# A change to a kernel

A Trainium2 kernel in Tile. Each change is traced through the code before it is run; then its result is given, and at the end why.

## The inputs

From the reference program:

~~~python
D_MODEL = 1024
BATCH = 1
SEQ = 1024
DEPTH = 2
DEC_BATCH = 8
DEC_SEQ = 8
PAST_LEN = 8192
PAGE_SIZE = 128
N_MIXERS = 2
CONV_WIDTH = 3
D_CONV = D_MODEL
N_HEADS = 8
QK_NOPE = 128
QK_ROPE = 64
QK_HEAD = QK_NOPE + QK_ROPE
V_HEAD = 128
KV_LORA = D_MODEL // 4
Q_LORA = 3 * D_MODEL // 8
D_MLA = N_HEADS * V_HEAD
ROPE_THETA = 10000.0
N_MEM = 256
MEM_HEADS = 4
MEM_HEAD_DIM = 128
D_MEM = MEM_HEADS * MEM_HEAD_DIM
D_BRANCH_CONV = D_CONV + D_MEM
D_BRANCH_MLA = D_MLA + D_MEM
CONV_SPLITS = [D_CONV, 2 * D_CONV, 3 * D_CONV, 3 * D_CONV + D_MEM]
MLA_SPLITS = [Q_LORA, Q_LORA + KV_LORA, Q_LORA + KV_LORA + QK_ROPE, Q_LORA + KV_LORA + QK_ROPE + D_MEM]
EPS = 1e-6
SM_SCALE = QK_HEAD ** -0.5
MEM_SCALE = MEM_HEAD_DIM ** -0.5
Q_BLOCK = 128
KV_BLOCK_PAGES_MAX = 16
kernel_name = 'hybrid_shortconv_mla_memory_step'
~~~

The reference program's inputs, by name, type and shape:

~~~text
x_prompt: float32 [1, 1024, 1024]
x_sample: float32 [8, 8, 1024]
mem_prompt: float32 [1, 256, 1024]
state_conv: float32 [8, 2, 1024]
cache_ckv: float32 [640, 128, 256]
cache_kpe: float32 [640, 128, 64]
cache_kscale: float32 [640, 128, 8]
cache_mem_k: float32 [2, 8, 256, 4, 128]
cache_mem_v: float32 [2, 8, 256, 4, 128]
page_table: int32 [8, 64]
conv_norm_g: float32 [1024]
conv_w_in: float32 [1024, 5120]
conv_w: float32 [3, 1024]
conv_w_out: float32 [1536, 1024]
mla_norm_g: float32 [1024]
mla_w_in: float32 [1024, 2752]
mla_q_lora_g: float32 [384]
mla_w_uq: float32 [384, 1536]
mla_ckv_g: float32 [256]
mla_w_uk: float32 [256, 8, 128]
mla_w_uv: float32 [256, 8, 128]
mla_q_g: float32 [192]
mla_k_g: float32 [192]
mla_w_out: float32 [1536, 1024]
mem_norm_g: float32 [2, 1024]
mem_w_kv: float32 [2, 1024, 1024]
mem_q_g: float32 [2, 128]
mem_k_g: float32 [2, 128]
~~~

## The kernel

This version passes the check below. Parts that the changes do not touch are left out, as marked.

~~~python
import numpy as np
MANUAL = False
import concourse.bass as bass
from concourse import mybir
F = mybir.dt.float32
R = mybir.dt.float32r
I32 = mybir.dt.int32
BF = mybir.dt.bfloat16
PSUM = bass.MemoryType.PSUM
DRAM = bass.MemoryType.DRAM
AF = mybir.ActivationFunctionType
ALU = mybir.AluOpType
# ... lines 13 to 15 left out
NP = 1024
NS = 64
NT = NP + NS
DB = 8
DS = 8
NPG = 64
NPOOL = 640
# ... lines 23 to 29 left out
MLAG = 2
# ... lines 31 to 46 left out
KL = list(range(6, 12)) + list(range(6))
NATB = 4
RECB = 2
# ... lines 50 to 71 left out
        self.p0, self.np, self.sample, self.chunks, self.side = p0, np_, sample, chunks, side
        self.T = np_ + (NS if sample else 0)
        self.tiles = [(128 * i, 128) for i in range(np_ // 128)] + ([(np_, NS)] if sample else [])
# ... lines 75 to 80 left out
def build(nc, tc, I, O):
    A, V, G, T, S = nc.scalar, nc.vector, nc.gpsimd, nc.tensor, nc.sync
    def pool(name, bufs=1, side=None, space=None):
# ... lines 84 to 91 left out
    class Pools:
        def __init__(self, side=None):
            self.open, self.side = [], side
        def new(self, name, bufs=1):
# ... lines 96 to 101 left out
        def close(self, n=None):
            n = len(self.open) if n is None else n
            for _ in range(n):
                self.open.pop().__exit__(None, None, None)
    base = Pools()
    NB = {"v": V, "g": G}[NBE]
# ... lines 108 to 116 left out
    def pst(tag, name):
        return psx.tile([128, 512], F, tag=tag, name=name, bufs=2 if tag == "s" else 1)
    vec = pc.tile([128, NV], F, name="vec")
    S.dma_start(out=vec, in_=I["vec"])
    ident = pc.tile([128, 128], F, name="ident")
    ones = pc.tile([128, 128], F, name="ones")
    G.memset(ones, 1.0)
# ... lines 124 to 130 left out
    def consts():
        S.dma_start(out=ident, in_=I["ident"])
        S.dma_start(out=stc, in_=I["stc"])
        S.dma_start(out=rows, in_=I["rows"][:, 0:RMK].broadcast_to([128, RMK]))
        S.dma_start(out=cmask, in_=I["cmask"])
        G.tensor_copy(idb, ident)
        G.tensor_copy(cmb, cmask)
        G.tensor_tensor(out=gq, in0=vcol(VGQ), in1=vcol(VGK), op=ALU.mult)
# ... lines 139 to 152 left out
    def split(h, l, src, he="a", le="v"):
        if he == "a":
            A.activation(h, src, AF.Copy)
        else:
            V.tensor_copy(h, src)
        sub(V if le == "v" else G, l, src, h)
    def mm3(out, wh, wl, xh, xl, first, last):
        T.matmul(out, wh, xh, start=first, stop=False)
        T.matmul(out, wh, xl, start=False, stop=False)
        T.matmul(out, wl, xh, start=False, stop=last)
    cnt = [0]
    sm = {}
    def rsqrt_(p, out, v, shape):
        cnt[0] += 1
        t = p.tile(shape, F, tag="rsq", name=f"rsq{cnt[0]}")
        P = shape[0]
        t, out, v = t[0:P], out, v
        V.tensor_scalar(out=out.bitcast(I32), in0=v.bitcast(I32), scalar1=-0.5, scalar2=float(0x5F3759DF), op0=ALU.mult, op1=ALU.add)
        for _ in range(3):
# ... lines 172 to 174 left out
    def stat_r(p, sqs, tiles, n, tag, eps=EPS, keep=None):
        nt = len(tiles)
        ps = pst("x", "stat" + tag)
# ... lines 178 to 188 left out
    def bcast_tok(p, r, tiles, Tn, tag):
        out = []
        for b0 in range(0, len(tiles), 4):
            ts = tiles[b0:b0 + 4]
            ps = pst("s" if len(tiles) > 4 else "x", "bc" + tag)
# ... lines 194 to 200 left out
    def split_g(h, l, x, c):
        A.activation(h, x, AF.Copy, scale=vcol(c))
        V.scalar_tensor_tensor(out=l, in0=x, scalar=vcol(c), in1=h.bitcast(F), op0=ALU.mult, op1=ALU.subtract)
# ... lines 204 to 206 left out
    def norm_T(pt, x, gcol, tiles, Tn, xH, xL, tag, le="g", ae=None, load=None):
        acc = pt.tile([128, Tn], F, name="sqa" + tag, tag="sqa")
        A.activation(acc, x[:, 0, :], AF.Square)
        for k in range(1, 8):
# ... lines 211 to 213 left out
            if ae and SQB[k % 2] == "g":
                G.tensor_tensor(out=sq, in0=x[:, k, :], in1=x[:, k, :], op=ALU.mult)
# ... lines 216 to 220 left out
    def norm_T2(pt, xk, acc, gcol, tiles, Tn, xH, xL, tag, le="g"):
# ... lines 222 to 232 left out
    class Stream:
        def __init__(self, pr, ph, srcs, ncol, tag, le="g", he="a", bufs=2, rbufs=None):
            self.pr, self.ph, self.srcs, self.n, self.tag, self.le, self.he, self.bufs = pr, ph, srcs, ncol, tag, le, he, bufs
            self.rbufs = rbufs or bufs
            self.raw, self.hl = {}, {}
            self.nl = self.nsp = 0
        def load_part(self, j, n):
            if j == 0:
                self.raw[0] = self.pr.tile([128, self.n], F, name="wr" + self.tag, tag="wr", bufs=self.rbufs)
                self.nl = 1
            c = slice(j * self.n // n, (j + 1) * self.n // n)
            S.dma_start(out=self.raw[0][:, c], in_=self.srcs[0][:, c])
        def load_to(self, i):
            while self.nl <= min(i, len(self.srcs) - 1):
# ... lines 247 to 250 left out
                self.raw[self.nl] = t
                self.nl += 1
        def parts(self):
# ... lines 254 to 256 left out
            t = self.raw.pop(self.nsp)
# ... lines 258 to 266 left out
        def get(self, i):
            self.hl.pop(i - 1, None)
# ... lines 269 to 279 left out
    def mem_kv(side=None):
        P = Pools(side)
        pp = P.new("mkv")
        x = pp.tile([128, 8, 256], F, name="memx")
        ws = Stream(pp, pp, [I["memw"][l, u] for l in range(2) for u in range(4)], 2048, "m", *M_ENG, rbufs=MRB)
        warm = pp.tile([128, 2], F, name="warm")
        A.activation(warm, ones[:, 0:2], AF.Copy)
        for j in range(4):
            S.dma_start(out=x[:, 2 * j:2 * j + 2, :], in_=I["memT"][:, 2 * j:2 * j + 2, :])
# ... lines 289 to 309 left out
        for l in range(2):
            gk = pp.tile([128, 128], F, name="gk", tag="gk")
            S.dma_start(out=gk, in_=I["rows"][:, RMK + 128 * l:RMK + 128 * (l + 1)].broadcast_to([128, 128]))
# ... lines 313 to 315 left out
            for u in range(4):
                wh, wl = ws.get(4 * l + u)
                pss = [mmt() for _ in range(2)]
# ... lines 319 to 325 left out
                for m, ps in enumerate(pss):
                    if u < 2:
                        V.tensor_copy(kn[m][:, 2 * u:2 * u + 2, :], ps[:, 0:256].rearrange("p (h d) -> p h d", h=2))
                        for h in range(2):
                            sc = pp.tile([128, 128], F, name="kscr", tag="kscr")
                            A.activation(sc, ps[:, h * 128:(h + 1) * 128], AF.Square, accum_out=ssq[:, 4 * m + 2 * u + h:4 * m + 2 * u + h + 1])
                    else:
                        A.activation(vt[m][:, (u - 2) * 256:(u - 1) * 256], ps[:, 0:256], AF.Copy, scale=sm["memn"][1][:, m:m + 1])
# ... lines 334 to 349 left out
                if u == 2:
                    kT = pp.tile([128, 4, 256], F, name="mkT", tag="mkT")
                    for m in range(2):
                        ps = pst("x", "mkt")
                        for h in range(4):
                            T.transpose(ps[:, h * 128:(h + 1) * 128], kn[m][:, h, :], ident)
                        A.activation(kT[:, :, m * 128:(m + 1) * 128], ps.rearrange("p (h t) -> p h t", h=4), AF.Copy, scale=vcol(VMQ + l))
# ... lines 357 to 365 left out
    def mem_part(l, g, pp, ws, qi, xH, xL, ydst, done, pq, rb=None, fill=None):
        nt = g.np // 128
        yd = {}
        if g.sample:
            QZ = pq.tile([128, 8, 160], F, name="mQZ")
            SQ = pq.tile([128, 2, 128], F, name="mSQ")
            G.memset(QZ, 0.0)
            sm["mem"] = QZ, SQ, yd
        def qpart(h, d):
# ... lines 375 to 382 left out
            for c0, n in g.chunks:
# ... lines 384 to 391 left out
                if m < n:
                    A.activation(QZ[:, :, 40 * h:40 * h + 8], ps[:, m:n].rearrange("p (b t) -> p b t", t=8), AF.Copy, scale=vcol(VMQ + l))
# ... lines 394 to 401 left out
            for j, (c0, n) in enumerate(g.chunks):
                ps = mmt()
                fm(ps, n, w, 8, xH, xL, c0)
                if j == 0:
                    st = pst("x", "mst")
# ... lines 407 to 417 left out
        def soft(d):
            d["P"] = []
            for i in range(0, nt, 2):
                ps = mmt("msc")
                for j in range(2):
                    c = slice((i + j) * 128, (i + j + 1) * 128)
                    mm3(ps[:, j * 256:(j + 1) * 256], d["qH"][:, c], d["qL"][:, c], d["kH"][:, 0:256], d["kL"][:, 0:256], True, True)
                yield 0.7
                mx = pp.tile([128, 2], F, name="mmx", tag="mmx", bufs=2)
                nb = pp.tile([128, 2], F, name="mnb", tag="mnb", bufs=2)
                ls = pp.tile([128, 2], F, name="mls", tag="mls", bufs=2)
                V.tensor_reduce(out=mx, in_=ps.rearrange("p (h m) -> p h m", h=2), axis=AX.X, op=ALU.max)
                V.scalar_tensor_tensor(out=nb, in0=mx, scalar=-1.0, in1=d["rs"][:, i:i + 2], op0=ALU.mult, op1=ALU.mult)
                pt = pp.tile([128, 2, 256], F, name="mP", tag="mP", bufs=2)
                for j in range(2):
                    A.activation(pt[:, j, :], ps[:, j * 256:(j + 1) * 256], AF.Exp, bias=nb[:, j:j + 1], scale=d["rs"][:, i + j:i + j + 1], accum_out=ls[:, j:j + 1])
# ... lines 434 to 437 left out
        def pvpart(d):
            h = d["h"]
            H, L = [pp.tile([128, 2, g.np], R, name=f"mPT{x}", tag=f"mPT{x}") for x in "HL"]
            for i in range(0, nt, 2):
                ps = pst("x", "mtr")
# ... lines 443 to 450 left out
            for c0 in range(0, g.np, 384):
                n = min(384, g.np - c0)
                y = mmt("my")
                for kb in range(2):
                    c = slice(256 + kb * 128, 256 + (kb + 1) * 128)
# ... lines 456 to 467 left out
        for _ in range(FILL if fill else 0):
            yield next(fill)
        yield from pvpart(prev)
    def samples(l, g, pp, nb):
        QZ, SQ, yd = sm["mem"]
        kv = []
        def load(n):
            while len(kv) <= min(n, 15):
# ... lines 476 to 478 left out
                S.dma_start(out=t, in_=I["cvm" if isv else "ckm"][l, 4 * gg + b].rearrange("p a f -> p (a f)"))
# ... lines 480 to 482 left out
        for gg in range(2):
            st = pst("x", "sst")
# ... lines 485 to 497 left out
            mx = pp.tile([128, 1], F, name="smx", tag="smx")
            V.tensor_reduce(out=mx, in_=ps[:, 0:256], axis=AX.X, op=ALU.max)
            V.scalar_tensor_tensor(out=mx, in0=mx, scalar=-1.0, in1=r, op0=ALU.mult, op1=ALU.mult)
            pt = pp.tile([128, 256], F, name="smp", tag="smp")
            ls = pp.tile([128, 1], F, name="sml", tag="sml")
            A.activation(pt, ps[:, 0:256], AF.Exp, bias=mx, scale=r, accum_out=ls)
# ... lines 504 to 506 left out
            tp = pst("s", "smt")
# ... lines 508 to 518 left out
            A.activation(yo, ps, AF.Copy)
            yield SY
            tp = pst("s", "smu")
# ... lines 522 to 530 left out
    def silu2(p, out, ps, n, rb=None):
# ... lines 532 to 535 left out
        A.activation(t[:, 0:n], ps[:, 0:n], AF.Tanh, scale=0.5)
        V.scalar_tensor_tensor(out=out, in0=t[:, 0:n], scalar=1.0, in1=ps[:, 0:n], op0=ALU.add, op1=ALU.mult)
    hist = pc.tile([128, 8, 2], F, name="hist")
    G.memset(hist, 0.0)
# ... lines 540 to 551 left out
    def in0(g, xH, xL, ytile, done, pq, last=None):
        P = Pools(g.side)
# ... lines 554 to 556 left out
        ws = Stream(pw, pw, [I["wi0"][u] for u in order], 1024, "i0", *(A_ENG if g.sample else W_ENG))
# ... lines 558 to 565 left out
        def conv(cb, u0, pp):
# ... lines 567 to 569 left out
            G.tensor_copy(vb[:, 0:2], hist[:, cb, :])
            if g.sample:
                vs = vb[:, 2 + g.np:].rearrange("p (b w) -> p b w", w=10)
                G.tensor_copy(vs[:, :, 0:2], stc[:, cb])
            for c0, n, ps in prod(u0):
                yield 0.01 * n
                A.activation(u[:, c0:c0 + n], ps[:, 0:n], AF.Copy)
# ... lines 577 to 584 left out
            if g.sample:
                parts.append((cv[:, g.np:].rearrange("p (b t) -> p b t", t=8), [vs[:, :, j:j + 8] for j in range(3)]))
                G.tensor_copy(newc[:, cb, 2:18].rearrange("p (b w) -> p b w", w=2), vs[:, :, 8:10])
                G.tensor_copy(hist[:, cb, :], vb[:, g.np:g.np + 2])
            else:
                G.tensor_copy(newc[:, cb, 0:2], vb[:, g.np:g.np + 2])
            for o, vv in parts:
                cw = [vcol(VCW + 3 * cb + j) for j in range(3)]
# ... lines 593 to 600 left out
            y = ytile(cb)
# ... lines 602 to 604 left out
            done(cb, y)
        half = 4 if g.sample else HB
        for cb in range(half):
            yield from conv(cb, 4 * cb, pp)
# ... lines 609 to 625 left out
        for cb in range(half, 8):
            if cb == 7 and last:
                last()
            yield from conv(cb, 8 + 4 * cb, pp)
# ... lines 630 to 640 left out
    def out0(g, get, xsrc, acc, keep, px=None, held=None, wpre=()):
        P = Pools(g.side)
# ... lines 643 to 645 left out
        def weights():
            p = P.new("p2w" + str(g.p0))
            ws = Stream(p, p, [I["wo0"][u][:, 768 * j:768 * (j + 1)] for u in range(8) for j in ((1, 0) if px and u == 7 else (0, 1))], 768, "o0", *(A_ENG if g.sample else W_ENG), bufs=2)
            ws.raw.update(enumerate(wpre))
# ... lines 650 to 663 left out
        for oc in range(8):
            xr = pp.tile([128, g.T], F, name="xr", tag="yld" if px else "xr", bufs=RXB if px else 2)
            S.dma_start(out=xr, in_=xsrc[:, oc, :])
            pss = [mmt() for _ in g.chunks]
            ks = KL if held is not None and oc == 7 else list(range(12))
            for j in range(2):
                wh, wl = ws.get(2 * oc + j)
                cp = list(zip(g.chunks, pss))
                kj = ks[6 * j:6 * j + 6]
                for k, ((c0, n), ps) in ([(k, c) for k in kj for c in cp] if oc == 0 or ks is KL else [(k, c) for c in cp for k in kj]):
                    kk = k % 6
                    mm3(ps[:, 0:n], wh[:, kk * 128:(kk + 1) * 128], wl[:, kk * 128:(kk + 1) * 128], yH[YB[k]][:, c0:c0 + n], yL[YB[k]][:, c0:c0 + n], k == ks[0], k == ks[-1])
# ... lines 676 to 697 left out
    def rope(p, out, src, cc, ss, m, nh, tag):
        t1 = p.tile([128, nh, 64], F, name="rp1" + tag, tag="rp1")
        t2 = p.tile([128, nh, 64], F, name="rp2" + tag, tag="rp2")
        cb = cc.rearrange("p (o f) -> p o f", o=1).broadcast_to([m, nh, 64])
        sb = ss.rearrange("p (o f) -> p o f", o=1).broadcast_to([m, nh, 64])
        V.tensor_tensor(out=t1[0:m], in0=src, in1=cb, op=ALU.mult)
        G.tensor_tensor(out=t2[0:m], in0=src, in1=sb, op=ALU.mult)
        V.tensor_tensor(out=out[:, :, 0:32], in0=t1[0:m, :, 0:32], in1=t2[0:m, :, 32:64], op=ALU.subtract)
        V.tensor_tensor(out=out[:, :, 32:64], in0=t2[0:m, :, 0:32], in1=t1[0:m, :, 32:64], op=ALU.add)
    def in1_kv(g, ws, pp, xH, xL, rb):
        wh = pp.tile([128, 8, 320], R, name="wnh")
        wl = pp.tile([128, 8, 320], R, name="wnl")
        def wnat(k):
            for kk in (k, k + 1):
                wr = pp.tile([128, 320], F, name="wnr", tag="wnr", bufs=2)
                S.dma_start(out=wr, in_=I["wi1n"][:, kk, :])
# ... lines 714 to 717 left out
        if g.sample:
            cs9 = pp.tile([128, 2, 64], F, name="cs9")
            S.dma_start(out=cs9[:, 0, :], in_=I["cos"][:, 8, :])
            S.dma_start(out=cs9[:, 1, :], in_=I["sin"][:, 8, :])
        for k in range(3):
# ... lines 723 to 735 left out
            if g.sample:
                G.tensor_copy(cqs[:, k, :], cq[:, g.np:g.T])
        wnat(6)
        V.scalar_tensor_tensor(out=acc, in0=acc1[g], scalar=EPS * 384 / D, in1=acc, op0=ALU.mult, op1=ALU.add)
# ... lines 740 to 747 left out
        V.tensor_scalar(out=ev, in0=xv, scalar1=EPS, scalar2=None, op0=ALU.mult)
        for c0, n, ps in bcast_tok(pp, xr, g.tiles, g.T, "n"):
            A.activation(rb[:, c0:c0 + n], ps[:, 0:n], AF.Copy)
        for i, (c0, m) in enumerate(g.tiles):
# ... lines 752 to 758 left out
            A.activation(scr[0:m], ps[0:m, 0:256], AF.Square, accum_out=s1[0:m])
            A.activation(scr[0:m, 0:64], ps[0:m, 256:320], AF.Square, scale=xr[0:m, i:i + 1], accum_out=sskp[0:m, gi:gi + 1])
# ... lines 761 to 763 left out
            ct = ckvs if m < 128 else pp.tile([128, 256], F, name="ckn", tag="ckn", bufs=2)
            V.scalar_tensor_tensor(out=ct[0:m], in0=ps[0:m, 0:256], scalar=r1[0:m], in1=rows[0:m, RCKV:RCKV + 256], op0=ALU.mult, op1=ALU.mult)
            kg = pp.tile([128, 1, 64], F, name="kg", tag="kg", bufs=2)
            kr = pp.tile([128, 1, 64], F, name="kr", tag="kr", bufs=2)
            V.scalar_tensor_tensor(out=kg[0:m, 0, :], in0=ps[0:m, 256:320], scalar=xr[0:m, i:i + 1], in1=rows[0:m, RKPE:RKPE + 64], op0=ALU.mult, op1=ALU.mult)
            cs = (cosp[:, i, :], sinp[:, i, :]) if m == 128 else (cs9[0:m, 0, :], cs9[0:m, 1, :])
            rope(pp, kr[0:m], kg[0:m], cs[0], cs[1], m, 1, "k")
            if m == 128:
                S.dma_start(out=O["ckv"][gi * 128:(gi + 1) * 128, :], in_=ct)
                S.dma_start(out=O["kpe"][gi * 128:(gi + 1) * 128, :], in_=kr.rearrange("p o f -> p (o f)"))
            else:
                S.dma_start(out=O["ckvs"], in_=ct)
                S.dma_start(out=O["kpes"], in_=kr[0:m].rearrange("p o f -> p (o f)"))
            tp = pst("x", "ckt")
            for cb in range(2):
                T.transpose(tp[:, cb * 128:cb * 128 + m], ct[0:m, cb * 128:(cb + 1) * 128], ident[0:m, 0:m])
            T.transpose(tp[0:64, 256:256 + m], kr[0:m, 0, :], ident[0:m, 0:m])
            src = tp[:, 0:256].rearrange("p (c t) -> p c t", c=2)[:, :, 0:m]
            if m == 128:
                ckT = pp.tile([128, 2, 128], F, name="ckT", tag="ckT", bufs=2)
                kpT = pp.tile([64, 128], F, name="kpT", tag="kpT", bufs=2)
                A.activation(ckT, src, AF.Copy)
                A.activation(kpT, tp[0:64, 256:256 + m], AF.Copy)
                S.dma_start(out=d_ck[:, :, gi * 128:(gi + 1) * 128], in_=ckT)
                S.dma_start(out=d_kp[:, gi * 128:(gi + 1) * 128], in_=kpT)
            else:
                A.activation(ckvsT, src, AF.Copy)
                A.activation(kpesT, tp[0:64, 256:256 + m], AF.Copy)
            yield 3.3
    def in1_mem(g, ws, pp, xH, xL, pq, rb):
        def done(h, y):
            S.dma_start(out=d_ym[h, :, g.p0:g.p0 + g.np], in_=y[:, 0:g.np])
        if g.sample:
            yield from mem_part(1, g, pp, ws, 3, xH, xL, lambda h: pq.tile([128, g.T], F, name=f"ym{h}"), done, pq, rb)
        else:
            yield from mem_part(1, g, pp, ws, 3, xH, xL, lambda h: pp.tile([128, g.T], F, name="ym", tag="ym", bufs=2), done, None, rb)
    def in1_z(g, N, ws, pp, xH, xL, rb):
        for h in range(8):
            if h == PREH and not g.sample:
                mla_load(N.new("pre"))
            w = ws.get(11 + h)
            s2 = pp.tile([128, g.T], F, name="z1", tag="z1", bufs=2)
            for c0, n in g.chunks:
                ps = mmt()
                fm(ps, n, w, 8, xH, xL, c0)
                yield 0.01 * n
                silu2(pp, s2[:, c0:c0 + n], ps, n, rb[:, c0:c0 + n])
            S.dma_start(out=d_s2[h, :, g.p0:g.p0 + g.np], in_=s2[:, 0:g.np])
            if g.sample:
                G.tensor_copy(s2s[:, h, :], s2[:, g.np:g.T])
    def rope_tab(p, i0, n):
        t = p.tile([128, 2, n, 64], F, name="rtab", tag="rtab")
        S.dma_start(out=t[:, 0], in_=I["cos"][:, i0:i0 + n, :])
        S.dma_start(out=t[:, 1], in_=I["sin"][:, i0:i0 + n, :])
        return t[:, 0], t[:, 1]
    def samp_prep():
        RP = Pools("right")
        pk = RP.new("sk")
# ... lines 822 to 829 stand in the diff
        I2 = pk.tile([128, NS], F, name="I2")
        S.dma_start(out=I2, in_=I["i2"])
        PTi = pk.tile([1, DB * NPG], I32, name="PTi")
        sm["ptload"] = S.dma_start(out=PTi, in_=I["pt"]).ins
        IX = pk.tile([128, DB * NPG // 2], I32, name="IX")
        iop = pk.tile([128, 1], F, name="iop")
        S.dma_start(out=iop, in_=I["iop"])
        for s in range(2):
            S.dma_start(out=IX[64 * s:64 * s + 64, :], in_=I["pt2"][s:s + 1, :].broadcast_to([64, 256]))
        V.tensor_scalar(out=IX, in0=IX, scalar1=64.0, scalar2=iop, op0=ALU.mult, op1=ALU.add)
        sm.update(QA=qaf, QPE=QPE, PsT=PsT, m0=m0, l0=l0, I2=I2, PTi=PTi, IX=IX)
        tp_ = Pools("right")
        p = tp_.new("st")
        wk = p.tile([128, 8, 256], F, name="swk")
        S.dma_start(out=wk, in_=I["wuk"].rearrange("h p f -> p h f"))
        kss = p.tile([NS, 8], F, name="kss_")
        scr = p.tile([NS, 512], F, name="kscr_", tag="scr512")
        for q in range(2):
            ps = mmt()
            for cb in range(2):
                T.matmul(ps[0:NS, :], ckvsT[:, cb, :], wk[:, 4 * q:4 * q + 4, cb * 128:(cb + 1) * 128], start=(cb == 0), stop=(cb == 1))
            A.activation(scr, ps[0:NS, :], AF.Square)
            V.tensor_reduce(out=kss[:, 4 * q:4 * q + 4], in_=scr.rearrange("p (h d) -> p h d", h=4), axis=AX.X, op=ALU.add)
        yield 8.0
        kv_ = p.tile([NS, 8], F, name="kv_")
        ks = p.tile([NS, 8], F, name="ks_")
        V.tensor_scalar(out=kv_, in0=kss, scalar1=sskp[0:NS, 8:9], scalar2=1.0 / 192, op0=ALU.add, op1=ALU.mult)
        V.tensor_scalar(out=kv_, in0=kv_, scalar1=EPS, scalar2=None, op0=ALU.add)
        rsqrt_(p, ks, kv_, [NS, 8])
        S.dma_start(out=O["kss"], in_=ks)
        ksx = p.tile([NS, 8, 8], F, name="ksx")
        V.tensor_copy(ksx, ks.rearrange("p (h o) -> p h o", o=1).broadcast_to([NS, 8, 8]))
        tp = pst("s", "ksxT")
        T.transpose(tp[0:NS, 0:NS], ksx.rearrange("p h t -> p (h t)"), ident[0:NS, 0:NS])
        KS = p.tile([NS, NS], F, name="KS")
        V.tensor_copy(KS, tp[0:NS, 0:NS])
        wq = p.tile([128, 3, 1536], F, name="swq")
        S.dma_start(out=wq, in_=I["wuq"])
        qn = p.tile([NS, 8, 192], F, name="qn")
        qf = qn.rearrange("p h d -> p (h d)")
        for c in range(3):
            ps = mmt()
            for k in range(3):
                T.matmul(ps[0:NS, :], cqs[:, k, :], wq[:, k, c * 512:(c + 1) * 512], start=(k == 0), stop=(k == 2))
            V.tensor_copy(qf[:, c * 512:(c + 1) * 512], ps[0:NS, :])
            yield 8.0
        sq = p.tile([NS, 8, 192], F, name="qsq")
        A.activation(sq, qn, AF.Square)
        qs = p.tile([NS, 8], F, name="qs")
        V.tensor_reduce(out=qs, in_=sq, axis=AX.X, op=ALU.add)
        r2 = p.tile([NS, 1], F, name="r2")
        rc = rcq[0:NS, 8:9]
        V.tensor_tensor(out=r2, in0=rc, in1=rc, op=ALU.mult)
        V.tensor_scalar(out=qs, in0=qs, scalar1=r2, scalar2=1.0 / 192, op0=ALU.mult, op1=ALU.mult)
        V.tensor_scalar(out=qs, in0=qs, scalar1=EPS, scalar2=None, op0=ALU.add)
        rq = p.tile([NS, 8], F, name="rq")
        rsqrt_(p, rq, qs, [NS, 8])
        V.tensor_scalar(out=rq, in0=rq, scalar1=rc, scalar2=None, op0=ALU.mult)
        gq_b = p.tile([NS, 192], F, name="gq_b")
        rqk = p.tile([NS, 256], F, name="rqk")
        S.dma_start(out=rqk, in_=I["rows"][:, RQN:RQN + 256].broadcast_to([NS, 256]))
        V.tensor_tensor(out=gq_b[:, 0:128], in0=rqk[:, 0:128], in1=rqk[:, 128:256], op=ALU.mult)
        V.tensor_copy(gq_b[:, 128:192], rows[0:NS, RQPE:RQPE + 64])
        for h in range(8):
            V.scalar_tensor_tensor(out=qn[:, h, :], in0=qn[:, h, :], scalar=rq[:, h:h + 1], in1=gq_b, op0=ALU.mult, op1=ALU.mult)
        qr = p.tile([NS, 8, 64], F, name="qr")
        cosp, sinp = rope_tab(p, 8, 1)
        rope(p, qr, qn[:, :, 128:192], cosp[0:NS, 0, :], sinp[0:NS, 0, :], NS, 8, "s")
        tpn = pst("s", "qnT")
        for h in range(8):
            T.transpose(tpn[:, h * 64:(h + 1) * 64], qn[:, h, 0:128], ident[0:NS, 0:NS])
        qnT = p.tile([128, 8, NS], F, name="qnT")
        A.activation(qnT, tpn.rearrange("p (h t) -> p h t", h=8), AF.Copy)
        tpe = pst("t", "qpT")
        for h in range(8):
            T.transpose(tpe[0:64, h * 64:(h + 1) * 64], qr[:, h, :], ident[0:NS, 0:NS])
        yield 8.0
# ... lines 907 to 914 stand in the diff
            ps = mmt()
            for h in range(8):
                T.matmul(ps[:, h * 64:(h + 1) * 64], wkT[:, h, cb * 128:(cb + 1) * 128], qnT[:, h, :], start=True, stop=True)
            V.tensor_copy(qar[:, cb].rearrange("p b h t -> p h b t"), ps.rearrange("p (h b t) -> p h b t", h=8, b=8))
            yield 8.0
        ps = mmt()
        for b in range(DB):
            o = ps[0:NS, b * 64:(b + 1) * 64]
            for cb in range(2):
                T.matmul(o, qaf[:, cb, b, :], ckvsT[:, cb, :], start=(cb == 0), stop=False)
            T.matmul(o, qpf[:, b, :], kpesT, start=False, stop=True)
        s0 = p.tile([NS, DB, NS], F, name="s0")
        mk = p.tile([NS, DB, NS], F, name="smask")
        S.dma_start(out=mk, in_=I["smask"])
        V.tensor_tensor(out=s0, in0=ps[0:NS, :].rearrange("p (b k) -> p b k", b=DB), in1=KS.rearrange("p (o k) -> p o k", o=1).broadcast_to([NS, DB, NS]), op=ALU.mult)
        V.tensor_tensor(out=s0, in0=s0, in1=mk, op=ALU.add)
        V.tensor_reduce(out=m0[0:64, :], in_=s0, axis=AX.X, op=ALU.max)
        A.activation(m0[64:128, :], m0[0:64, :], AF.Copy)
        V.tensor_tensor(out=s0, in0=s0, in1=m0[0:64, :].rearrange("p (b o) -> p b o", o=1).broadcast_to([NS, DB, NS]), op=ALU.subtract)
        A.activation(s0, s0, AF.Exp, scale=SM)
        V.memset(l0, 0.0)
        V.tensor_reduce(out=l0[0:64, :], in_=s0, axis=AX.X, op=ALU.add)
        tps = pst("s", "psT")
        for b in range(DB):
            T.transpose(tps[0:NS, b * 64:(b + 1) * 64], s0[:, b, :], ident[0:NS, 0:NS])
        A.activation(PsT, tps[0:NS, :].rearrange("p (b k) -> p b k", b=DB), AF.Copy)
        tp_.close()
        yield 8.0
    def samp_attn():
        RP = sm["RP"]
        QA, QPE, PsT, m0, l0, I2, PTi, IX = (sm[k] for k in ("QA", "QPE", "PsT", "m0", "l0", "I2", "PTi", "IX"))
        p = RP.new("sa")
        prec = RP.new("sr")
        NU, UB, CU = 64, 8, 2
        raw, natr, st, acc, regs = {}, {}, {}, {}, {}
        def load_rec(u):
            if u >= NU:
# ... lines 952 to 960 stand in the diff
            natr[u] = []
            for j in range(4):
                if j % 2 == 0:
                    t = p.tile([128, 2, 512], F, name="nat", tag="nat", bufs=NATB)
# ... lines 965 to 987 stand in the diff
        def soft(c):
            b = CU * c // UB
            d = st[c]
            first_c = CU * c % UB == 0
            mold = m0[:, b:b + 1] if first_c else st[c - 1]["mx"]
            lold = l0[:, b:b + 1] if first_c else st[c - 1]["l"]
            nb = p.tile([128, 1], F, name="nb", tag="nb", bufs=2)
            V.tensor_scalar(out=nb, in0=d["mx"], scalar1=-SM, scalar2=None, op0=ALU.mult)
            al = p.tile([128, 1], F, name="al", tag="al", bufs=3)
            A.activation(al, mold, AF.Exp, bias=nb, scale=SM)
            ls = p.tile([128, CU], F, name="ls", tag="ls", bufs=2)
            for i in range(CU):
                A.activation(d["s"][i], d["s"][i], AF.Exp, bias=nb, scale=SM, accum_out=ls[:, i:i + 1])
            lt = p.tile([128, 1], F, name="lt", tag="lt", bufs=2)
            V.tensor_reduce(out=lt, in_=ls, axis=AX.X, op=ALU.add)
            ln = p.tile([128, 1], F, name="ln", tag="ln", bufs=3)
            V.scalar_tensor_tensor(out=ln, in0=lold, scalar=al, in1=lt, op0=ALU.mult, op1=ALU.add)
            d.update(al=al, l=ln)
        def tr(u):
            c, i = u // CU, u % CU
            tp = pst("t", "ptp")
            for j in range(4):
                T.transpose(tp[:, j * 128:(j + 1) * 128], st[c]["s"][i][:, j * 128:(j + 1) * 128], ident)
            return tp
        def trev(u, tp):
            PT = p.tile([128, 4, 2, 64], F, name="PT", tag="PT", bufs=2)
            src = tp.rearrange("p (j a r) -> p j a r", j=4, a=2)
            if PT_ENG[u % len(PT_ENG)] == "a":
                A.activation(PT, src, AF.Copy)
            else:
                V.tensor_copy(PT, src)
            return PT
        def pv(u, PT):
            b, c, i = u // UB, u // CU, u % CU
            d = st[c]
            if u % UB == 0:
                ac = p.tile([128, 256], F, name="acc", tag="acc", bufs=2)
                ps = pst("v", "pv0")
                T.matmul(ps[0:64, 0:256], PsT[:, b, :], ckvs, start=True, stop=True)
                G.memset(ac[64:128, :], 0.0)
                A.activation(ac[0:64, :], ps[0:64, 0:256], AF.Copy)
                acc[b] = ac
            if i == 0:
                d["v"] = pst("v", "pv")
            n = natr.pop(u)
            for j in range(4):
                for ab in range(2):
                    T.matmul(d["v"][64 * ab:64 * ab + 64, 0:256], PT[:, j, ab, :], n[j][:, ab * 256:ab * 256 + 256], start=(i == 0 and j == 0), stop=(i == CU - 1 and j == 3))
        def pvend(u):
            b, c, i = u // UB, u // CU, u % CU
            if i == CU - 1:
                d = st[c]
                V.scalar_tensor_tensor(out=acc[b], in0=acc[b], scalar=d["al"], in1=d["v"][:, 0:256], op0=ALU.mult, op1=ALU.add)
                if u % UB == UB - 1:
                    fin(b, d["l"], d["mx"])
                d["s"] = None
        def fin(b, l, m):
# ... lines 1045 to 1048 left out
            A.activation(sw[0:64], lm[64:128], AF.Copy)
            A.activation(sw[64:128], lm[0:64], AF.Copy)
# ... lines 1051 to 1054 left out
            A.activation(w[:, 0:1], m, AF.Exp, bias=mm, scale=SM)
            A.activation(w[:, 1:2], sw[:, 1:2], AF.Exp, bias=mm, scale=SM)
# ... lines 1057 to 1061 left out
            ps = pst("t", "ol")
            for cb in range(2):
                T.matmul(ps[:, cb * 64:(cb + 1) * 64], acc[b][:, cb * 128:(cb + 1) * 128], dd, start=True, stop=True)
            A.activation(olT[:, :, :, b * 8:(b + 1) * 8], ps[:, 0:128].rearrange("p (c h t) -> p c h t", c=2, h=8), AF.Copy)
            del acc[b]
        LAG = CU
        regs["last"] = sm["ptload"]
# ... lines 1069 to 1094 left out
        S.dma_start(out=cq, in_=d_cq)
        sm["pre"] = cq, rope_tab(p, 0, 8)
    def mla_pre():
        P = Pools("right")
# ... lines 1099 to 1101 left out
        pk = P.new("mk_")
        cqH = pk.tile([128, 3, NP], R, name="cqH")
        cqL = pk.tile([128, 3, NP], R, name="cqL")
        ckH = pk.tile([128, 2, NP], R, name="ckH")
        ckL = pk.tile([128, 2, NP], R, name="ckL")
        ssq = pk.tile([128, 16, 8], F, name="ssq")
        fac = pk.tile([128, 16], F, name="fac")
        V.tensor_copy(ssq[:, 0:8, :], sskp[:, 0:8].rearrange("p (i o) -> p i o", o=1).broadcast_to([128, 8, 8]))
        V.memset(fac[:, 0:8], 1.0 / 192)
        V.scalar_tensor_tensor(out=fac[:, 8:16], in0=rcq[:, 0:8], scalar=1.0 / 192, in1=rcq[:, 0:8], op0=ALU.mult, op1=ALU.mult)
        pw = P.new("mw_")
        wq = Stream(pw, pw, [I["wuqn"][h] for h in range(8)], 384, "q", bufs=1)
        pw2 = P.new("mw2_")
        wk = Stream(pw2, pw2, [I["wuk"][h] for h in range(8)], 256, "k", bufs=1)
        pw3 = P.new("mw3_")
        wv = Stream(pw3, pw3, [I["wuv"][h] for h in range(4)], 512, "v", bufs=1)
# ... lines 1118 to 1131 left out
        S.dma_start(out=wr, in_=I["wuqp"])
        raw = load(d_ck[:, 0, :])
# ... lines 1134 to 1139 left out
        for i in range(8):
# ... lines 1141 to 1146 left out
            V.tensor_reduce(out=ssq[:, 8 + i, :], in_=sq, axis=AX.X, op=ALU.add)
# ... lines 1148 to 1151 left out
            tp = pst("s", "qpt")
# ... lines 1153 to 1155 left out
            A.activation(qt, tp.rearrange("p (h t) -> p h t", h=4), AF.Copy)
            S.dma_start(out=d_qp[:, :, i * 128:(i + 1) * 128].rearrange("h p t -> p h t"), in_=qt)
            if i in CKI[0:2]:
                k = CKI.index(i)
                split(ckH[:, k, :], ckL[:, k, :], raw, "a", "g")
                raw = load(d_ck[:, 1, :]) if k == 0 else load(d_kp, 64)
            if i == CKI[2]:
                for q in (slice(0, 64), slice(64, 128)):
                    A.activation(kpH[q], raw[0:64], AF.Copy)
                sub(V, kpL[0:64], raw[0:64], kpH[0:64])
                A.activation(kpL[64:128], kpL[0:64].bitcast(F), AF.Copy)
# ... lines 1167 to 1170 left out
    def mla():
# ... lines 1172 to 1177 left out
        def psplit(le, h, l, ps, scale=1.0):
            if le == "g":
                t = p.tile([128, 512], F, name="araw", tag="araw", bufs=3)
                A.activation(t, ps, AF.Copy, scale=scale)
                G.tensor_copy(h, t)
                sub(G, l, t, h)
            else:
                A.activation(h, ps, AF.Copy, scale=scale)
                if isinstance(scale, float):
                    sub(V, l, ps, h)
                else:
                    V.scalar_tensor_tensor(out=l, in0=ps, scalar=scale, in1=h.bitcast(F), op0=ALU.mult, op1=ALU.subtract)
        def prep(h):
# ... lines 1191 to 1201 left out
            for c in range(2):
# ... lines 1203 to 1210 left out
                q = slice(c * 512, (c + 1) * 512)
                A.activation(qp[0:64, q], qr[0:64, q], AF.Copy)
                sub(G, qp[64:128, q], qr[0:64, q], qp[0:64, q])
# ... lines 1214 to 1223 left out
            st = pst("v", "ast")
# ... lines 1225 to 1229 left out
            st = pst("v", "ast2")
# ... lines 1231 to 1240 left out
            tk = pst("v", "tk")
# ... lines 1242 to 1268 left out
        def soft(h, i):
            d = hd[h]
            kv = (i + 1) * 128
            ss = p2[0].tile([128, NP], F, name="ass", tag="ass", bufs=MLAG + 2)
            mx = None
            for c0 in range(0, kv, 512):
# ... lines 1275 to 1277 left out
                q = slice(i * 128, (i + 1) * 128)
                k = slice(c0, c0 + n)
# ... lines 1280 to 1287 left out
                V.tensor_tensor_reduce(out=ss[:, c0:c0 + n], in0=o, in1=d["kb"][:, c0:c0 + n], scale=1.0, scalar=-3.0e38 if mx is None else mx, op0=ALU.mult, op1=ALU.max, accum_out=mn)
                mx = mn
            nb = p.tile([128, 1], F, name="anb", tag="anb", bufs=2)
            V.scalar_tensor_tensor(out=nb, in0=mx, scalar=-1.0, in1=d["rq"][:, i:i + 1], op0=ALU.mult, op1=ALU.mult)
            ls = p.tile([128, 1], F, name="als", tag="als", bufs=3)
            A.activation(ss[:, 0:kv], ss[:, 0:kv], AF.Exp, bias=nb, scale=d["rq"][:, i:i + 1], accum_out=ls)
            V.reciprocal(out=ls, in_=ls)
            return ss, ls
        def scale(i, ss, ls):
            kv = (i + 1) * 128
            if SCL[i] == "a":
                A.activation(ss[:, 0:kv], ss[:, 0:kv], AF.Copy, scale=ls)
            else:
                V.tensor_scalar(out=ss[:, 0:kv], in0=ss[:, 0:kv], scalar1=ls, scalar2=None, op0=ALU.mult)
        PTs = {}
        def tr(i, ss):
            out = []
            for b0 in range(0, i + 1, 4):
                nb = min(4, i + 1 - b0)
                ps = pst("s", "atp")
                for b in range(nb):
                    T.transpose(ps[:, b * 128:(b + 1) * 128], ss[:, (b0 + b) * 128:(b0 + b + 1) * 128], ident)
# ... lines 1310 to 1322 left out
        def pvl(h, i, H, L):
            d = hd[h]
            vH, vL = d["v"]
            o = pst("t", "aO")
            hc = slice((h % 2) * 128, (h % 2) * 128 + 128)
# ... lines 1328 to 1331 left out
            def end():
                V.scalar_tensor_tensor(out=d["s2"], in0=d["s2"], scalar=0.5, in1=o[:, 0:256], op0=ALU.mult, op1=ALU.mult)
                (G if (h, i) == (7, 7) else S).dma_start(out=d_ys[h, :, t0:t0 + 256], in_=d["s2"])
# ... lines 1335 to 1338 left out
        for _ in range(5):
# ... lines 1340 to 1344 left out
        for _ in g0:
            next(vg, None)
        for _ in vg:
            pass
        pend, pvq = [], []
        def flush():
            if pvq:
                return pvl(*pvq.pop())
        def step(h, i, ss):
            t = tr(i, ss)
            flush()
            trs(h, i, t)
        for h in range(8):
# ... lines 1358 to 1362 left out
            for i in range(8):
# ... lines 1364 to 1369 left out
                ss, ls = soft(h, i)
                pend.append((h, i, ss))
                if SLAG == 0:
                    scale(i, ss, ls)
# ... lines 1374 to 1377 left out
                if len(pend) > MLAG:
                    step(*pend.pop(0))
                if SLAG == 1:
                    scale(i, ss, ls)
                yield
            for _ in nxt:
# ... lines 1384 to 1393 left out
    def samp_y():
        RP = sm["RP"]
        p = RP.new("sy")
        wv = p.tile([128, 4, 512], F, name="swv")
        S.dma_start(out=wv, in_=I["wuv"].rearrange("h p f -> p h f"))
        ps = pst("t", "sy")
        for h in range(8):
            for cb in range(2):
                c = cb * 256 + (h % 2) * 128
                T.matmul(ps[:, h * 64:(h + 1) * 64], wv[:, h // 2, c:c + 128], olT[:, cb, h, :], start=(cb == 0), stop=(cb == 1))
# ... lines 1404 to 1409 left out
    def load_y(t, b):
        if b < 8:
            S.dma_start(out=t, in_=d_ys[b])
        else:
            S.dma_start(out=t[:, 0:NP], in_=d_ym[b - 8])
            G.tensor_copy(t[:, NP:NT], yms[:, b - 8, :])
# ... lines 1416 to 1419 left out
    def out1_pre():
        PR = Pools("right")
        py = PR.new("o1y")
        pw = PR.new("o1w")
        ws = Stream(pw, pw, [I["wo1"][u] for u in range(8)], 1536, "o1", *O_ENG, rbufs=1)
# ... lines 1425 to 1439 left out
        yield [mmt() for _ in CH], yt, ws, PR, r, py.tile([128, 256], F, name="o1s2")
# ... lines 1441 to 1443 left out
    def out1():
        pss, yt, ws, PR, pre, end = sm["o1"]
        P = Pools()
# ... lines 1447 to 1453 left out
        def get(b):
            if b == KS[len(YPRE)]:
                return pre
            return load_y(yld.pop() if yld else ph.tile([128, NT], F, name="yld1", tag="yld1", bufs=YLB), b)
# ... lines 1458 to 1462 left out
        for oc in range(8):
# ... lines 1464 to 1467 left out
            else:
                pss = [mmt() for _ in CH]
# ... lines 1470 to 1493 left out
        py = L.new("pya")
# ... lines 1495 to 1507 left out
    def group_b(g, xin):
# ... lines 1509 to 1522 left out
        py = L.new("pyb")
# ... lines 1524 to 1536 left out
        def last():
            rx.append(RX.new("rx"))
            for j in range(2):
                wpre.append(rxt())
                S.dma_start(out=wpre[j], in_=I["wo0"][0][:, 768 * j:768 * (j + 1)])
# ... lines 1542 to 1544 left out
        yield from in0(g, xH, xL, lambda b: pre[7] if b == 7 else py.tile([128, g.T], F, name="yr", tag="yr", bufs=2), done, None, last)
# ... lines 1546 to 1564 left out
    def layer1(g, N, xH, xL, pq, start=None):
# ... lines 1566 to 1569 left out
        ws = Stream(pw, pw, [I["wi1"][u] for u in range(19)], 1024, "i1", *(A_ENG if g.sample else W_ENG))
# ... lines 1571 to 1597 left out
    def run(*gens):
        for g in gens:
            for _ in g:
# ... lines 1601 to 1634 left out
    fr = chain(group_a(GA, I["xA"]), ["P"], samp_prep(), ["S"], samp_attn(), samp_y(), ["Y", "pre"], mla_pre(), ["X"])
    fl = chain(mem_kv(), group_b(GB, I["xB"]), mla(), out1())
    interleave(fl, fr, RAT)
    S.dma_start(out=O["newc"], in_=newc)
    cpx.__exit__(None, None, None)
    cpm.__exit__(None, None, None)
    base.close()
    cdram.__exit__(None, None, None)
def _tables():
    inv = np.float32(1.0) / (10000.0 ** (np.arange(0, 64, 2) / 64)).astype(np.float32)
    pos = np.concatenate([np.arange(NP), np.tile(8192 + np.arange(DS), DB), np.zeros(64)]).astype(np.float32)
    ang = (pos[:, None] * inv[None, :]).astype(np.float32)
    c, s = np.cos(ang.astype(np.float64)).astype(np.float32), np.sin(ang.astype(np.float64)).astype(np.float32)
    lay = lambda a: np.ascontiguousarray(np.concatenate([a, a], 1).reshape(9, 128, 64).transpose(1, 0, 2))
    return lay(c), lay(s)
def prepare(inp):
    i = {k: np.asarray(v) for k, v in inp.items()}
    C = np.ascontiguousarray
    fmaj = lambda x: C(x.reshape(-1, 8, 128).transpose(2, 1, 0))
    def units(w, cols):
        k = w.shape[0] // 128
        return C(np.stack([w[:, c:c + 128].reshape(k, 128, 128).transpose(1, 0, 2).reshape(128, k * 128) for c in cols]))
    a = {}
    xp, xs = i["x_prompt"].reshape(NP, D), i["x_sample"].reshape(NS, D)
    a["xA"] = fmaj(np.concatenate([xp[:PA], xs]))
    a["xB"] = fmaj(xp[PA:])
    a["memT"] = fmaj(i["mem_prompt"].reshape(256, D))
    cols = []
    for cb in range(8):
        if cb == 4:
            for h in range(4):
                cols += [3072 + h * 128, 3584 + 1024 + h * 128]
        cols += [cb * 128, 2048 + cb * 128, 3584 + cb * 128, 1024 + cb * 128]
    a["wi0"] = units(i["conv_w_in"], cols)
    a["wo0"] = units(i["conv_w_out"].reshape(12, 128, 1024)[YB].reshape(1536, 1024), range(0, 1024, 128))
    w1 = i["mla_w_in"]
    a["wi1"] = units(w1, [0, 128, 256] + [c + h * 128 for h in range(4) for c in (704, 1216 + 1024)] + [1216 + h * 128 for h in range(8)])
    a["wi1n"] = C(w1[:, 384:704].reshape(8, 128, 320).transpose(1, 0, 2))
    wq = i["mla_w_uq"].reshape(3, 128, 8, 192)
    a["wuqn"] = C(wq[..., :128].transpose(2, 1, 0, 3).reshape(8, 128, 384))
    a["wuqp"] = C(wq[..., 128:].transpose(1, 0, 2, 3).reshape(128, 3, 512))
    a["wuq"] = C(i["mla_w_uq"].reshape(3, 128, 1536).transpose(1, 0, 2))
    wk = i["mla_w_uk"].reshape(2, 128, 8, 128)
    a["wuk"] = C(wk.transpose(2, 1, 0, 3).reshape(8, 128, 256))
    a["wukT"] = C(i["mla_w_uk"].transpose(2, 1, 0))
    a["wuv"] = C(i["mla_w_uv"].reshape(2, 128, 4, 256).transpose(2, 1, 0, 3).reshape(4, 128, 512))
    a["wo1"] = units(i["mla_w_out"], range(0, 1024, 128))
    a["memw"] = C(i["mem_w_kv"].reshape(2, 8, 128, 4, 256).transpose(0, 3, 2, 1, 4).reshape(2, 4, 128, 2048))
    a["ckm"] = C(i["cache_mem_k"].transpose(0, 1, 4, 3, 2))
    a["cvm"] = C(i["cache_mem_v"].reshape(2, 8, 2, 128, 512).transpose(0, 1, 3, 2, 4))
    a["stc"] = C(i["state_conv"].reshape(8, 2, 8, 128).transpose(3, 2, 0, 1))
    vec = np.empty((128, NV), np.float32)
    col = lambda v: v.reshape(-1, 128).T
    vec[:, VG0:VG0 + 8] = col(i["conv_norm_g"])
    vec[:, VG1:VG1 + 8] = col(i["mla_norm_g"])
    vec[:, VGM:VGM + 16] = col(i["mem_norm_g"])
    vec[:, VGQL:VGQL + 3] = col(i["mla_q_lora_g"])
    vec[:, VGQ] = i["mla_q_g"][:128]
    vec[:, VGK] = i["mla_k_g"][:128]
    vec[:, VMQ:VMQ + 2] = i["mem_q_g"].T
    vec[:, VCW:VCW + 24] = i["conv_w"].reshape(3, 8, 128).transpose(2, 1, 0).reshape(128, 24)
    a["vec"] = vec
    a["rows"] = C(np.concatenate([i["mla_ckv_g"], i["mla_q_g"][128:], i["mla_k_g"][128:], i["mem_k_g"].reshape(-1), i["mla_q_g"][:128], i["mla_k_g"][:128]])[None])
    pt = i["page_table"].reshape(1, DB * NPG)
# ... lines 1699 to 1712 stand in the diff
    a["i2"] = C(np.concatenate([np.eye(64), np.eye(64)]).astype(np.float32))
    a["iop"] = (np.arange(128) % 64).astype(np.float32)[:, None].copy()
    q = np.arange(128)
    a["cmask"] = np.where(q[:, None] >= q[None, :], 0.0, NEG).astype(np.float32)
    r = np.arange(64)
    ok = (np.arange(8)[None, :, None] == r[None, None, :] // 8) & (r[:, None, None] % 8 >= r[None, None, :] % 8)
    a["smask"] = np.where(ok, 0.0, NEG).astype(np.float32)
    a["cos"], a["sin"] = _tables()
    return a
OUTS = dict(yT=(128, 8, NT), newc=(128, 8, 18), ckv=(NP, 256), kpe=(NP, 64), ksT=(8, NP), ckvs=(NS, 256), kpes=(NS, 64), kss=(NS, 8), mk=(2, 256, 512), mv=(2, 256, 512))
def finish(r):
    C = np.ascontiguousarray
    y = r["yT"].transpose(2, 1, 0).reshape(NT, D)
    nc_ = r["newc"]
    cp = nc_[:, :, 0:2].transpose(2, 1, 0).reshape(1, 2, D)
    cs = nc_[:, :, 2:18].reshape(128, 8, 8, 2).transpose(2, 3, 1, 0).reshape(8, 2, D)
    return (C(y[:NP])[None], C(y[NP:]).reshape(DB, DS, D), C(cp), C(cs),
            r["ckv"][None], r["kpe"][None], C(r["ksT"].T)[None],
            r["ckvs"].reshape(DB, DS, 256), r["kpes"].reshape(DB, DS, 64), r["kss"].reshape(DB, DS, 8),
            r["mk"].reshape(2, 1, 256, 4, 128), r["mv"].reshape(2, 1, 256, 4, 128))
def kernel(**inputs):
    import concourse.bacc as _bacc
    import concourse.tile as _tile
    from concourse.bass_utils import run_bass_kernel_spmd as _run
    arrays = prepare(inputs)
    nc = _bacc.Bacc("TRN2", target_bir_lowering=False, num_devices=1)
    I = {k: nc.dram_tensor(k, v.shape, mybir.dt.from_np(v.dtype), kind="ExternalInput").ap() for k, v in arrays.items()}
    O = {k: nc.dram_tensor("out_" + k, s, F, kind="ExternalOutput").ap() for k, s in OUTS.items()}
    with _tile.TileContext(nc) as tc:
        build(nc, tc, I, O)
    r = _run(nc, [arrays], core_ids=[0]).results[0]
    return finish({k: np.asarray(r["out_" + k]).reshape(s) for k, s in OUTS.items()})
~~~

## The check

Each version is built for the chip and then run in the instruction-level simulator with its race detector on. The run must end, and the outputs must be finite and agree with the reference within bounds. A version can fail by a data race, a semaphore race, a deadlock, NaN or inf, wrong values, a read of memory that it has not written, or a refusal by the build. The simulator fills memory that was never written with NaN and refuses most reads of bytes that still belong to an earlier tile. Tile gives a tile its slot at its first write; tiles of one tag take their slots in the order in which the code first writes them, while other ready work may be reordered; a deadlock over slots is found when the kernel is built.

## Change 1, to the kernel above

~~~diff
--- before.py
+++ after.py
@@ -822,8 +822,7 @@
         sm["RP"], sm["pk"] = RP, pk
         qar = pk.tile([128, 2, DB, 8, 8], F, name="qar")
         qaf = qar.rearrange("p c b h t -> p c b (h t)")
-        QPE = pk.tile([128, DB, 2, 64], F, name="QPE")
-        G.memset(QPE, 0.0)
+        QPE = pk.tile([128, DB, 64], F, name="QPE")
         PsT = pk.tile([NS, DB, NS], F, name="PsT")
         m0 = pk.tile([128, DB], F, name="m0")
         l0 = pk.tile([128, DB], F, name="l0")
@@ -907,8 +906,8 @@
         qpr = p.tile([64, DB, 8, 8], F, name="qpr")
         V.tensor_copy(qpr.rearrange("p b h t -> p h b t"), tpe[0:64, :].rearrange("p (h b t) -> p h b t", h=8, b=8))
         qpf = qpr.rearrange("p b h t -> p b (h t)")
-        V.tensor_copy(QPE[0:64, :, 0, :], qpf)
-        A.activation(QPE[64:128, :, 1, :], qpf, AF.Copy)
+        V.tensor_copy(QPE[0:64], qpf)
+        A.activation(QPE[64:128], qpf, AF.Copy)
         wkT = p.tile([128, 8, 256], F, name="wkT")
         S.dma_start(out=wkT, in_=I["wukT"])
         for cb in range(2):
@@ -952,9 +951,10 @@
                 return
             with tc.issue_after(regs["last"]):
                 v = nc.values_load_multi_w_load_instructions(PTi[0:1, 8 * u:8 * u + 8], engines=[ET.SP], min_val=0, max_val=NPOOL - 1)[1]
-            t = raw[u] = prec.tile([128, 8, 384], F, name="rec", tag="rec", bufs=RECB)
+            t = raw[u] = prec.tile([128, 8 * 384 + 64], F, name="rec", tag="rec", bufs=RECB)
             for i in range(8):
-                regs["last"] = S.dma_start(out=t[:, i, :], in_=I["rec"][bass.ds(v[i], 1), :, :].rearrange("o p f -> (o p) f")).ins
+                k = 64 * (i // 4)
+                regs["last"] = S.dma_start(out=t[:, 384 * i + k:384 * i + k + 384], in_=I["rec"][bass.ds(v[i], 1), :, k:k + 384].rearrange("o p f -> (o p) f")).ins
         def load_nat(u):
             if u >= NU:
                 return
@@ -965,23 +965,25 @@
                     natr[u] += [t[:, 0, :], t[:, 1, :]]
                 q = 4 * u + j
                 G.indirect_dma_start(out=t[:, j % 2, :], out_offset=None, in_=I["nat"], in_offset=bass.IndirectOffsetOnAxis(ap=IX[:, q:q + 1], axis=0), bounds_check=NPOOL * 64 - 1)
+        def part(t, o):
+            return t[:, 64:].rearrange("p (i f) -> p i f", i=8)[:, :, o:o + 64]
         def scores(u):
             b = u // UB
             s = pst("s", "sAB")
             t = raw[u]
-            for cb, ab in ((cb, ab) for cb in range(3) for ab in range(2)):
-                o = s[64 * ab:64 * ab + 64, :]
-                if cb < 2:
-                    T.matmul(o, QA[:, cb, b, :], t[:, :, cb * 128 + ab * 64:cb * 128 + ab * 64 + 64], start=(cb == 0), stop=False)
-                else:
-                    T.matmul(o, QPE[:, b, ab, :], t[:, :, 256:320], start=False, stop=True)
+            for cb, ab in ((cb, ab) for cb in range(2) for ab in range(2)):
+                T.matmul(s[64 * ab:64 * ab + 64, :], QA[:, cb, b, :], part(t, cb * 128 + ab * 64), start=(cb == 0), stop=False)
+            kp = t[:, 0:1536].rearrange("p (i f) -> p i f", i=4)[:, :, 0:64], part(t, 320)[:, 4:8, :]
+            for x, ab in ((x, ab) for x in range(2) for ab in range(2)):
+                q = slice(64 * (ab ^ x), 64 * (ab ^ x) + 64)
+                T.matmul(s[64 * ab:64 * ab + 64, 256 * x:256 * x + 256], QPE[q, b, :], kp[x][q], start=False, stop=(x == 1))
             return s
         def combine(u, s):
             b, c = u // UB, u // CU
             ss = p.tile([128, 512], F, name="ss", tag="ss", bufs=2 * CU)
             mx = p.tile([128, 1], F, name="mx", tag="mx", bufs=4)
             init = st[c]["mx"] if u % CU else (m0[:, b:b + 1] if u % UB == 0 else st[c - 1]["mx"])
-            V.tensor_tensor_reduce(out=ss.rearrange("p (g k) -> p g k", g=8), in0=s.rearrange("p (g k) -> p g k", g=8), in1=raw.pop(u)[:, :, 320:384], scale=1.0, scalar=init, op0=ALU.mult, op1=ALU.max, accum_out=mx)
+            V.tensor_tensor_reduce(out=ss.rearrange("p (g k) -> p g k", g=8), in0=s.rearrange("p (g k) -> p g k", g=8), in1=part(raw.pop(u), 256), scale=1.0, scalar=init, op0=ALU.mult, op1=ALU.max, accum_out=mx)
             d = st.setdefault(c, {"s": []})
             d["mx"] = mx
             d["s"].append(ss)
@@ -1699,14 +1701,16 @@
     a["pt"] = C(pt)
     a["pt2"] = C(pt.reshape(256, 2).T)
     ckv = i["cache_ckv"]
-    rec = np.empty((NPOOL, 128, 384), np.float32)
+    rec = np.empty((NPOOL, 128, 448), np.float32)
+    kpe = i["cache_kpe"].transpose(0, 2, 1)
+    ks = i["cache_kscale"].transpose(0, 2, 1)
     for cb in range(2):
-        rec[:, :, cb * 128:(cb + 1) * 128] = ckv[:, :, cb * 128:(cb + 1) * 128].transpose(0, 2, 1)
-    rec[:, 0:64, 256:320] = i["cache_kpe"][:, 0:64].transpose(0, 2, 1)
-    rec[:, 64:128, 256:320] = i["cache_kpe"][:, 64:128].transpose(0, 2, 1)
-    ks = i["cache_kscale"].transpose(0, 2, 1)
+        rec[:, :, 64 + cb * 128:192 + cb * 128] = ckv[:, :, cb * 128:(cb + 1) * 128].transpose(0, 2, 1)
     for ab in range(2):
-        rec[:, 64 * ab:64 * ab + 64, 320:384] = np.repeat(ks[:, :, 64 * ab:64 * ab + 64], 8, axis=1)
+        h = slice(64 * ab, 64 * ab + 64)
+        rec[:, h, 0:64] = kpe[:, :, h]
+        rec[:, h, 320:384] = np.repeat(ks[:, :, h], 8, axis=1)
+        rec[:, h, 384:448] = kpe[:, :, 64 - 64 * ab:128 - 64 * ab]
     a["rec"] = rec
     a["nat"] = C(ckv.reshape(NPOOL, 2, 64, 256).transpose(0, 2, 1, 3).reshape(NPOOL * 64, 512))
     a["ident"] = np.eye(128, dtype=np.float32)
~~~

### Trace

1. The hunks in order.
- Hunk 1: `QPE` in pool `pk` shrinks from `[128, DB, 2, 64]` to `[128, DB, 64]`; `G.memset(QPE, 0.0)` is removed.
- Hunk 2: both partition halves of `QPE` are written from `qpf`.
- Hunk 3: tag `rec` grows to `8 * 384 + 64` = 3136 columns; page `i` is loaded with shift `k = 64 * (i // 4)` on both sides.
- Hunk 4: new `part`; the rope term of `scores` becomes four matmuls of 64 contraction rows into the PSUM tile `s` (tag `s`, one bank); `combine` reads `part(raw.pop(u), 256)`.
- Hunk 5: host `rec` becomes 448 columns wide with a new order.

2. Hunks 1 and 2. Is any byte of `QPE` left unwritten without the memset? `V.tensor_copy(QPE[0:64], qpf)` covers partitions 0..63, 8 × 64 columns. `A.activation(QPE[64:128], qpf, AF.Copy)` covers 64..127. Both have shape [64, 8, 64], all in SBUF, and the tile is fully written. The memset carried only a write-after-write edge on `QPE`, which goes with it harmlessly.

3. Hunk 5, host columns, for partition half `ab`:
- 0:64 holds kpe (rope dimension on partitions) of tokens in half `ab`.
- 64:192 and 192:320 hold ckv transposed, cb 0 and 1.
- 320:384 holds the key scale of half `ab`.
- 384:448 holds `kpe[:, :, 64 - 64 * ab:128 - 64 * ab]`: tokens 64:128 for ab = 0, tokens 0:64 for ab = 1, the other half.
All 448 columns of the `np.empty` array are filled on both halves.

4. Hunk 3, the loads.
- i = 0: tile 0:384 from source 0:384.
- i = 3: tile 1152:1536 from source 0:384.
- i = 4: k = 64, tile 1600:1984 from source 64:448.
- i = 7: tile 2752:3136 from source 64:448, ending exactly at 3136 and 448.
Tile column 384i + c holds source column c in every case. Columns 1536:1600 are never written. Growth is 256 bytes per slot, 512 bytes with `RECB = 2`, while `QPE` gives back 2 KiB per partition.

5. Does any read touch the gap 1536:1600? `part(t, o)` gives page i the tile columns 64 + 384i + o, 64 wide, that is source column 64 + o.
- ckv: o = 0, 64, 128, 192 gives source 64..320. Page 3 ends at 1152 + 320 = 1472; page 4 starts at 64 + 1536 = 1600.
- scale: o = 256 gives source 320:384. Page 3 reads 1472:1536, ending at the gap.
- `kp[1] = part(t, 320)[:, 4:8, :]`: page 4 reads 1920:1984, page 7 reads 3072:3136. Page 3 would read 1536:1600, and the slice `4:8` leaves it out.
- `kp[0]`: columns 0, 384, 768, 1152, each 64 wide, written by pages 0..3.
No addressed element lies in the gap.

6. The values of the rope term. Output half `ab` of `s` needs the kpe of token half `ab`.
- x = 0, ab = 0: q = 0:64, source 0:64 on half 0, tokens 0:64. Right. Columns 0:256 are pages 0..3.
- x = 0, ab = 1: q = 64:128, tokens 64:128. Right.
- x = 1, ab = 0: q = 64:128, source 384:448 on half 1, tokens 0:64. Right. Columns 256:512 are pages 4..7.
- x = 1, ab = 1: q = 0:64, source 384:448 on half 0, tokens 64:128. Right.
`QPE[q, b, :]` holds the same query on both halves, and both operands start at the same partition. The arithmetic matches the old version.

7. Accumulation bits. For each `ab`, cb = 0 has `start=True` over all 512 columns of two quadrants, which sets every bit there. The ab = 1 start clears only quadrants 2 and 3. All later matmuls have `start=False` and add. Each output half gets its single `stop` on its last matmul, x = 1. The Trainium skill, page "PSUM — Partial Sum Buffer", states that the last flag has no observable effect on the chip. The sums are right if the writes do not collide.

8. The neighbours on TensorE. The four new matmuls contract over 64 partitions. The Trainium skill, page "TensorE: Matmul & The Clock Gate", states that the row tile follows the operands' start partition, the column tile follows the output's start partition, and matmuls in distinct row groups run concurrently, a few nanoseconds apart. In issue order:
- M1: row 0, output partitions 0:64, columns 0:256.
- M2: row 64, output partitions 64:128, columns 0:256.
- M3: row 64, output partitions 0:64, columns 256:512.
- M4: row 0, output partitions 64:128, columns 256:512.
`pst` makes `[128, 512]` fp32, 2048 bytes per partition, so all four write one bank.

9. Do two row tiles share a bank and quadrant? M1 and M2 differ in row tile but write quadrants 0,1 against 2,3. M2 and M3 share row tile 64. M3 and M4 differ in row tile and in quadrants. So direct neighbours are arranged apart. M1 and M3 are not: row tiles 0 and 64, both on quadrants 0 and 1 of the bank. M2 and M4 likewise share quadrants 2 and 3 from row tiles 64 and 0.

10. Does M2 keep M1 and M3 apart? The four sit at four distinct tile positions: (0,0), (64,64), (64,0), (0,64). That is the row-and-column packing in which all tiles overlap. M2 starts just after M1, and M3, on another column tile than M2, starts just after M2, while M1 still streams 256 columns. Matmuls start and end in program order, which does not make M3 start after M1 ends. Disjoint columns do not help: the Trainium skill, page "PSUM — Partial Sum Buffer", states that a different address in the same bank and quadrant still collides, that two TensorE writes from different row tiles of one tiling mode into one bank and quadrant raise the collision error, and that software has to synchronise them. Tile gives two TensorE instructions queue order only, and `scores` holds no wait and uses the single tile `s`. The old code contracted over all 128 partitions with a zero-padded `QPE`, so it had one row tile; that protection is what the change removes.

11. Remaining places. In `combine`, `in0` is PSUM and `in1` is SBUF of shape [128, 8, 64], legal and read after the eight loads by Tile's tracking. The slot use of `rec` is unchanged. Lines 1069 to 1094, which call `scores`, are left out; they trace nothing between matmuls of one call.

12. Weighing. Layout, bounds, values and space all close. The one fault is in step 10: M1 with M3 and M2 with M4 write one bank and quadrant from different row tiles with nothing holding one until the other has ended. It arises at the first call, `scores(0)`, and at every later one. The residual doubt is whether the detector counts the instruction in between as separation, or whether the build refuses the pattern first. The forecast is a PSUM bank conflict, reported as a data race.

Verdict before the run: it fails with a data race (chance of passing: 36 in 100).

### Result

The version failed with a data race.

~~~text
PsumBankConflict: PSUM bank conflict (core 0): PE WRITE(sAB_7242) and the earlier PE WRITE(sAB_7242) both use PSUM bank 5, partitions 0-31, and nothing orders them: the earlier instruction is PE instruction #3975 and engine PE is only synchronized with PE instructions through #3896. PSUM collision: two Tensor Engine matmuls from different row tiles (stationary operands at SBUF partitions 0 and 64, tiling mode 64x64) write the same PSUM bank quadrant (partitions 0-63 and 0-63) without ordering. The PE array runs different row tiles of one tiling mode concurrently; on trn2 this is NRT error 1004 (PSUM_COLLISION) at 4 or more fp32 columns per matmul and silently wrong sums at 1-2 columns.
Prior Instruction I-7247 :  PE Matmult out=[dt.float32@sAB_7242_set:[[512, 64], [1, 256]]] in=[dt.float32@rec_7055_set:[[3136, 64], [384, 4], [1, 64]], dt.float32@QPE_6415_set:[[512, 64], [1, 64]]] start_tensor_calc=False stop_tensor_calc=False tile_size=(64, 64) tile_position=(0, 0) 
Current Instruction I-7249 :  PE Matmult out=[dt.float32@sAB_7242_set+256:[[512, 64], [1, 256]]] in=[dt.float32@rec_7055_set+202624:[[3136, 64], [384, 4], [1, 64]], dt.float32@QPE_6415_set+32768:[[512, 64], [1, 64]]] start_tensor_calc=False stop_tensor_calc=True tile_size=(64, 64) tile_position=(64, 0) 
~~~

## Trying a fix

Steps 9 and 10 found this: I-7247 is M1 (`x = 0`, `ab = 0`, row tile 0) and I-7249 is M3 (`x = 1`, `ab = 0`, row tile 64), both writing `sAB` bank 5, partitions 0-63. Each output half must keep one row tile, without `ab ^ x`; the host columns 384:448 must then hold the same token half.

~~~diff
--- before.py
+++ after.py
@@ -976,5 +976,5 @@
             kp = t[:, 0:1536].rearrange("p (i f) -> p i f", i=4)[:, :, 0:64], part(t, 320)[:, 4:8, :]
             for x, ab in ((x, ab) for x in range(2) for ab in range(2)):
-                q = slice(64 * (ab ^ x), 64 * (ab ^ x) + 64)
+                q = slice(64 * ab, 64 * ab + 64)
                 T.matmul(s[64 * ab:64 * ab + 64, 256 * x:256 * x + 256], QPE[q, b, :], kp[x][q], start=False, stop=(x == 1))
             return s
@@ -1711,5 +1711,5 @@
         rec[:, h, 0:64] = kpe[:, :, h]
         rec[:, h, 320:384] = np.repeat(ks[:, :, h], 8, axis=1)
-        rec[:, h, 384:448] = kpe[:, :, 64 - 64 * ab:128 - 64 * ab]
+        rec[:, h, 384:448] = kpe[:, :, h]
     a["rec"] = rec
     a["nat"] = C(ckv.reshape(NPOOL, 2, 64, 256).transpose(0, 2, 1, 3).reshape(NPOOL * 64, 512))
~~~

Output partitions 0-63 now take only row tile 0, and partitions 64-127 only row tile 64, so both crossed pairs disappear while the compact `QPE` and 64-row contractions stay. Pages 4 to 7 read their own token half, matching the query copy on the same partitions. Sizes, matmul count, start and stop flags are unchanged. The remaining risk is a second fault after these matmuls, in `combine` or the left-out callers; it looks small. Chance of passing: 90 in 100.

The patched version passed the check.

The run confirms that the check accepts one row tile per output half; it was not made on a chip. The patch cures the fault. It gives up the crossed packing: columns 384:448 now repeat 0:64, so the shift `k` serves only a copy.

"must keep one row tile" is too strong: separate banks or a wait would also do. "now take only row tile 0" holds for the rope term; the `QA` matmuls contract over 128 rows.

## Why change 1 failed

The rule is the one cited in step 10: different row tiles of one tiling mode must not write one bank and quadrant without synchronisation, disjoint columns included.

The fault is real on a chip too: the message reports error 1004 from 4 fp32 columns per matmul, and these write 256.

The trace in hindsight. Steps 9 and 10 decided it. The result settles step 12's doubts: M2 in between is no separation, and the build did not refuse.

Step 2 is false in "carried only a write-after-write edge": the old matmul read all 128 partitions of `QPE[:, b, ab, :]`, so the zeros were also read after the write. The finding there stands.

The pair M2 with M4 is not reported; the patched version puts both on row tile 64. Step 11 assumed that left-out lines call `scores`.

To carry over. When matmuls contract over fewer than 128 rows and start at different partitions, list row tile, PSUM bank and quadrants for every matmul that writes the bank, and compare all pairs that nothing orders, not only neighbours. Where two row tiles of one tiling mode meet on one bank and quadrant, even with disjoint columns, lay the data out so that one row tile serves that quadrant, or use separate banks or a wait.
